# A change to a kernel

A Trainium2 kernel in raw Bass. Each change is traced through the code before it is run; then its result is given, and at the end why.

## The inputs

From the reference program:

~~~python
D_MODEL = 1024
BATCH = 1
SEQ = 512
DEPTH = 2
DEC_BATCH = 1
DEC_SEQ = 32
PAST_LEN = 512
CHUNK = 64
Q_BLOCK = 128
N_EVEN = (DEPTH + 1) // 2
N_ODD = DEPTH // 2
A_WIDTH = D_MODEL // 2
A_QK_DIM = 64
A_V_DIM = 2 * A_QK_DIM
A_HEADS = A_WIDTH // A_V_DIM
B_WIDTH = D_MODEL // 2
B_DK = 128
B_HEADS = B_WIDTH // B_DK
B_DV = B_WIDTH // B_HEADS
C_WIDTH = D_MODEL
C_DK = 128
C_DV = 128
C_HEADS = C_WIDTH // C_DK
CONV_W = 4
D_FF = 2816
EVEN_PROJ = 3 * A_WIDTH + 4 * B_WIDTH
ODD_PROJ = 4 * C_WIDTH + 2 * C_HEADS
NORM_EPS = 1e-6
DIFF_NORM_EPS = 1e-5
kernel_name = 'hybrid_streaming_encoder_step'
~~~

The reference program's inputs, by name, type and shape:

~~~text
x_prompt: float32 [1, 512, 1024]
x_sample: float32 [1, 32, 1024]
cache_attn_k: float32 [1, 1, 512, 4, 2, 64]
cache_attn_v: float32 [1, 1, 512, 4, 128]
state_hgrn: float32 [1, 1, 4, 128, 128]
state_delta: float32 [1, 1, 8, 128, 128]
cache_conv: float32 [1, 1, 3, 3072]
ffn1_norm: float32 [2, 1024]
ffn1_w_in: float32 [2, 1024, 5632]
ffn1_w_out: float32 [2, 2816, 1024]
mix_norm: float32 [2, 1024]
ffn2_norm: float32 [2, 1024]
ffn2_w_in: float32 [2, 1024, 5632]
ffn2_w_out: float32 [2, 2816, 1024]
even_w_in: float32 [1, 1024, 3584]
diff_lambda: float32 [1, 4, 64]
diff_norm: float32 [1, 128]
hgrn_lb_logits: float32 [2, 512]
hgrn_norm: float32 [1, 128]
even_w_out: float32 [1, 1024, 1024]
odd_w_in: float32 [1, 1024, 4112]
conv_w: float32 [1, 4, 3072]
delta_A_log: float32 [1, 8]
delta_dt_bias: float32 [1, 8]
delta_norm: float32 [1, 128]
odd_w_out: float32 [1, 1024, 1024]
final_norm: float32 [1024]
~~~

## The kernel

This version passes the check below. Parts that the changes do not touch are left out, as marked.

~~~python
import math
from contextlib import ExitStack
import numpy as np
import concourse.bass as bass
from concourse import mybir
F32 = mybir.dt.float32
F32R = mybir.dt.float32r
I32 = mybir.dt.int32
ACT = mybir.ActivationFunctionType
ALU = mybir.AluOpType
AX_X = mybir.AxisListType.X
ds = bass.ds
P = 128
D = 1024
KT = D // P
SEQ = 512
DEC = 32
T = SEQ + DEC
TOKENS = (slice(0, 288), slice(288, T))
PCOLS = (slice(224, 512), slice(0, T - 288))
PAT = 224
# ... lines 22 to 26 left out
PLAIN_PARTS = ((0, 8),)
TH = T // 2
KH = KT // 2
# ... lines 30 to 36 left out
NB = SEQ // BLK
# ... lines 38 to 47 left out
        self.sem = ctx.enter_context(nc.semaphore(name))
        self.credit = credit
    def at(self, count):
        value = count + self.credit
        return max(value, 0) if isinstance(value, int) else value
# ... lines 53 to 56 left out
        self.sem, self.credit = sem, credit
# ... lines 58 to 99 left out
        self.nc, self.at, self.end = nc, start, end
# ... lines 101 to 106 left out
def program(nc, io, stop_after=None):
    with ExitStack() as ctx:
        build(nc, ctx, io)
def build(nc, ctx, io):
# ... lines 111 to 130 left out
    eps = sb("eps", [P, 2])
# ... lines 132 to 135 left out
    ps = ctx.enter_context(nc.psum_tensor("ps", [P, 8, 512], F32))
# ... lines 137 to 141 left out
    def rows_split(dve, row, done):
        r = row.shape[0]
# ... lines 144 to 152 stand in the diff
    base = Overlay(nc, (nc.sbuf_base + 31) // 32 * 32, top)
# ... lines 154 to 156 left out
    sample_at.end = base.at
# ... lines 158 to 254 left out
    dgate = gate_at.buf("dgate", [P, KT, T])
# ... lines 256 to 281 left out
    sprompt = both(dv_blk, "sprompt")
# ... lines 283 to 285 left out
    touch = dw_.buf("touch", [P, 8])
    tri_s = sample_at.buf("tri_s", [P, P])
    causal_s = sample_at.buf("causal_s", [P, P])
    (sW, sBT, sBl, sX, sU, sZ, sEg, sKn, sRt, sR, sV, sO, sSq) = [sample_at.buf(f"s{i}", [P, 2, P]) for i in range(13)]
# ... lines 290 to 395 left out
    hg_turn = sig("hg_turn")
    hg_og = sig("hg_og")
    hg_hi = sig("hg_hi")
# ... lines 399 to 435 left out
    dl_nat = sig("dl_nat")
# ... lines 437 to 453 left out
    dl_orc = again(hg_rec, NB + 1)
    dl_on = again(hg_on, NB + 1)
    dl_ot = again(hg_turn, NB + 1)
    dl_og = again(hg_og, NB + 1)
    dl_hi = again(hg_hi, NB + 1)
    dl_lo = again(hg_lo, NB + 1)
    dl_up = sig("dl_up")
    dl_s = sig("dl_s")
    dl_stored = sig("dl_stored")
# ... lines 463 to 465 left out
    sm_dve = again(cols_ready, 2)
    sm_scaled = again(lam_psum, 1)
# ... lines 468 to 478 left out
    U_ODD = 21
# ... lines 480 to 482 left out
        def __init__(self, f, at, kind, pair, s=0, part=0):
# ... lines 484 to 526 left out
    def entry(op):
        e = op_entry[op]
        flat = lambda w: w[e // 4][:].rearrange("p k n -> p (k n)")[:, (e % 4) * KH * P:(e % 4 + 1) * KH * P]
# ... lines 530 to 541 left out
    def split_hi(act, u, slot, kt=KT):
# ... lines 543 to 547 left out
    def split_lo(dve, u, slot, kt=KT):
# ... lines 549 to 564 left out
    def tile(buf, m):
        return buf[:, m, :] if isinstance(m, int) else buf[:, ds(m, 1), :].rearrange("p a t -> p (a t)")
# ... lines 567 to 632 left out
    def op_split_hi(act, u, i):
        op, slot = u.op + i, u.raw % 2
# ... lines 635 to 643 left out
    def op_split_lo(dve, u, i):
        op, nk = u.op + i, block_nk(u, i)
        hi, lo = entry(op)
# ... lines 647 to 863 left out
    def weight_sum_dve(dve, u, k):
        if u.kind != "seven":
            return
        s, slot, out = u.seven, u.raw % 2, sums_of(u)
# ... lines 868 to 884 left out
    def ffn_lead_dve(dve, f, n):
        g0, units, c0 = 2 * LEAD_PAIRS * f, ffns[f], U_FFN[f]
        def gate(j, c):
# ... lines 888 to 894 left out
            nc.vector.tensor_tensor(two(gbuf[c][:]), halves(c), two(rstd[:]), ALU.mult).then_inc(gate_scaled.sem, 1)
# ... lines 896 to 1028 left out
    def ffn_seven_dve(dve, u):
        before, pair, outs, side = ffns[u.f][u.at - 1], u.seven // 2, outs_before[u.seven], u.seven % 2
# ... lines 1031 to 1069 left out
    def ffn_mid_dve(dve, u):
        before, v = ffns[u.f][u.at - 1], ffns[u.f][u.at + 1]
# ... lines 1072 to 1094 left out
    def ffn_last_dve(dve, u, n, next_unit, final):
        f, q = u.f, u.pair
        before = ffns[f][u.at - 1]
# ... lines 1098 to 1128 left out
    def out_pe(pe, u0, o, parts, rh, rl, n, src_ready, between=None, jj0=0):
        for jj in range(jj0, 2):
            for q in range(2):
                for i, (k0, k1) in enumerate(parts):
                    step = q * len(parts) + i
                    u = u0 + 2 * len(parts) * jj + step
                    slot = step % 2
# ... lines 1136 to 1151 left out
                    for c in range(2):
                        if i == 0:
                            pe.wait_ge(x_ready.sem, x_ready.at(8 * n + 4 * jj + 2 * q + c - 3))
# ... lines 1155 to 1161 left out
    def hgrn_part(pe, slot, rh, rl):
        for b in range(2):
            pe.wait_ge(hg_lo.sem, hg_lo.at(3 if b == 0 else 5))
            for c in range(2):
                for k in range(KT // 2, KT):
                    w_hi, w_lo = wh[slot][:, k, c * P:(c + 1) * P], wl[slot][:, k, c * P:(c + 1) * P]
                    for a, (w, r) in enumerate(((w_hi, rh), (w_hi, rl), (w_lo, rh))):
                        last = nc.tensor.matmul(ps[:, 2 * c + b, PCOLS[b]], w, r[:, k, TOKENS[b]],
# ... lines 1170 to 1172 left out
    def out_act(act, u0, parts, n, end, split_made=False):
        final = end
        def pair(jj, q, end):
            for i in range(len(parts)):
                step = q * len(parts) + i
                if not (end and q == 1 and i == len(parts) - 1) and not (split_made and jj == 0 and q == 0):
                    split_hi(act, u0 + 2 * len(parts) * jj + step + 1, (step + 1) % 2, next_kt(parts, i))
            for c in range(2):
                feed_act(act, n, 4 * jj + 2 * q + c, c, not final)
# ... lines 1182 to 1188 stand in the diff
                step = q * len(parts) + i
                if not (end and q == 1 and i == len(parts) - 1) and not (split_made and jj == 0 and q == 0):
                    split_lo(dve, u0 + 2 * len(parts) * jj + step + 1, (step + 1) % 2, next_kt(parts, i))
            for c in range(2):
                m = 4 * jj + 2 * q + c
                if c == 0:
# ... lines 1195 to 1201 stand in the diff
                    m = 4 * jj + 2 * q + c
                    dve.wait_ge(x_ready.sem, x_ready.at(8 * n + m + 1))
                    nc.vector.tensor_scalar(yt[:, m, :], x[:, m, :], gain(6, m), None, ALU.mult).then_inc(y_scaled.sem, 1)
            else:
                for c in range(2):
                    feed_dve(dve, n, 4 * jj + 2 * q + c)
        for jj in range(2):
            for q in range(2):
                pair(jj, q, end and jj == 1)
# ... lines 1211 to 1221 left out
    def stream(sp, u, slot, dst, src):
        raw_free(sp, raw_index(u))
        sp.dma_start(dst, src).then_inc(raw_loaded[slot].sem, 16)
    def stream_ffn(sp, f, w_in, w_out):
        wi = w_in.rearrange("(k p) n -> p k n", p=P)
        wo = w_out.rearrange("(k p) n -> p k n", p=P)
        for u in ffns[f]:
            slot = u.raw % 2
# ... lines 1230 to 1239 left out
            sp.dma_start(dst, src).then_inc(raw_loaded[slot].sem, 16)
# ... lines 1241 to 1272 left out
    def att_act_steps(act, h):
# ... lines 1274 to 1295 left out
        def first():
# ... lines 1297 to 1300 left out
            nc.scalar.activation(qdec[64:P, DEC:2 * DEC], att[64:P, h, SEQ:T], ACT.Copy).then_inc(qd_ready.sem, 1)
# ... lines 1302 to 1316 left out
        def second():
# ... lines 1318 to 1322 left out
            nc.scalar.activation(att[:, h, 0:SEQ], ps[:, 7, :], ACT.Copy).then_inc(o_copied.sem, 1)
            copy_pt(4)
            act.wait_ge(tr_psum.sem, tr_psum.at(TR * h + TR))
            nc.scalar.activation(att[:, h, SEQ:T], ps[:, 6, 0:DEC], ACT.Copy).then_inc(tr_copied.sem, 1)
# ... lines 1327 to 1330 left out
    def att_dve_steps(dve, h, evac):
# ... lines 1332 to 1338 left out
        def softmax_in(b):
# ... lines 1340 to 1345 left out
            if b == NB:
                for i, (lo, hi) in enumerate(((0, PAST), (PAST, PAST + DEC))):
                    nc.vector.scalar_tensor_tensor(out=scd[:, lo:hi], in0=alibi_dec[:, lo:hi], scalar=slopes[0:2 * DEC, h:h + 1],
                                                   in1=ps[0:2 * DEC, 4 + i, 0:hi - lo], op0=ALU.mult, op1=ALU.add).then_inc(biased.sem, 1)
# ... lines 1350 to 1401 left out
    def att_pe_steps(pe, h):
# ... lines 1403 to 1416 left out
        def sample_kv():
            bank6(2)
            nc.tensor.transpose(ps[0:DEC, 6, 0:P], ks[:, SEQ:T], ident[:])
            nc.tensor.transpose(ps[0:DEC, 6, P:2 * P], vs[:, SEQ:T], ident[:]).then_inc(tr_psum.sem, 1)
# ... lines 1421 to 1426 left out
        def scores(b):
            pe.wait_ge(biased.sem, biased.at(10 * h + 2 * b))
            if b == NB:
# ... lines 1430 to 1432 left out
                nc.tensor.matmul(ps[0:2 * DEC, 5, 0:DEC], qdec[:], ks[:, SEQ:T], start=True, stop=True).then_inc(sc_psum.sem, 1)
# ... lines 1434 to 1594 left out
        for at in range(0, P, 32):
# ... lines 1596 to 1657 left out
    class HChain:
# ... lines 1659 to 1669 left out
        def rows(self):
            return hon[0:DEC] if self.a == SAMPLE else self.tokens(hb, 8)
# ... lines 1672 to 1676 left out
        def bank(self, i, m, rows=None):
            return ps[0:rows or self.n, i, 0:HEADS * m].rearrange("p (h t) -> p h t", h=HEADS)
        def halves(self, buf, half):
            return buf.rearrange("p h (x two f) -> p h x two f", two=2, f=half)
# ... lines 1681 to 1701 left out
    def hgrn_act(act):
# ... lines 1703 to 1714 left out
        def root(hg):
# ... lines 1716 to 1739 left out
    def hgrn_dve(dve):
# ... lines 1741 to 1790 left out
        def scale(hg):
# ... lines 1792 to 1917 left out
    def odd_proj_pe(pe, n):
# ... lines 1919 to 1959 left out
        for v in range(16):
            s = v % 2
            pe.wait_ge(lo_done.sem, lo_done.at(U_ODD + v + 1))
# ... lines 1963 to 2006 left out
    def gates_act_exp(act):
        act.wait_ge(gt.sem, gt.at(3))
        nc.scalar.activation(gz[:, :, :, 2], gz[:, :, :, 1], ACT.Exp)
        nc.scalar.activation(nexpa[:], adt[:, 0:8], ACT.Exp).then_inc(gta.sem, 1)
# ... lines 2011 to 2026 left out
        for at in range(0, P, 32):
# ... lines 2028 to 2032 left out
    def gates_dve_row(dve):
        dve.wait_ge(ab_psum.sem, ab_psum.at(1))
        nc.vector.tensor_tensor(two(gate_row), halves(3), two(rstd[:]), ALU.mult).then_inc(ab_row.sem, 1)
# ... lines 2036 to 2067 left out
    def conv_dve(dve, n):
        def tile_ready(i):
            if i % 2 == 0:
                dve.wait_ge(proj_c0.sem, proj_c0.at(I_ODD // 2 + i // 2 + 1))
            else:
                dve.wait_ge(unit_done.sem, unit_done.at(U_ODD + i // 2 + 1))
        def conv_tile(i):
# ... lines 2075 to 2077 left out
            flat = ps[:, 2 * p:2 * p + 2, :].rearrange("p a n -> p (a n)")
            nc.vector.tensor_tensor(pre[c][:, 3:3 + SEQ], flat[:, PAT:PAT + SEQ], rstd[:, 0:SEQ], ALU.mult)
            nc.vector.tensor_copy(pre[c][:, 3 + SEQ:6 + SEQ], cols[:, 7 * KT + 4 + 7 * i:7 * KT + 7 + 7 * i])
            nc.vector.tensor_tensor(pre[c][:, 6 + SEQ:PADT], flat[:, PAT + SEQ:PAT + T], rstd[:, SEQ:T], ALU.mult).then_inc(proj_out.sem, 1)
# ... lines 2082 to 2092 left out
        def unit_norm(p):
            i = L2_ORDER[p]
            dve.wait_ge(l2_wide.sem, l2_wide.at(p + 1))
            nc.vector.scalar_tensor_tensor(out=two(db[:, i, :]), in0=halves(side_banks(p)), scalar=P ** -0.5 if i < 8 else 1.0,
                                           in1=two(db[:, i, :]), op0=ALU.mult, op1=ALU.mult).then_inc(l2_done.sem, 1)
        def gate_tile(i):
            tile_ready(i)
            nc.vector.tensor_tensor(two(dgate[:, i - 24, :]), halves(odd_banks(i)), two(rstd[:]), ALU.mult).then_inc(proj_out.sem, 1)
# ... lines 2101 to 2140 left out
    def conv_act(act, n):
        def conv_silu(i):
            act.wait_ge(tap.sem, tap.at(3 * i + 3))
            nc.scalar.activation(db[:, i, 0:SEQ], cacc[i % 2][:, 0:SEQ], ACT.Silu)
            nc.scalar.activation(db[:, i, SEQ:T], cacc[i % 2][:, SEQ + 3:SEQ + 3 + DEC], ACT.Silu).then_inc(conv_done.sem, 1)
# ... lines 2146 to 2149 left out
        def first_tap(i):
            act.wait_ge(proj_out.sem, proj_out.at(I_ODD + i + 1))
            nc.scalar.activation(cacc[i % 2][:], pre[i % 2][:, 0:PADT - 3], ACT.Copy,
                                 scale=cols[:, 7 * KT + 7 * i:7 * KT + 7 * i + 1]).then_inc(tap0.sem, 1)
        def gate_silu(i):
            act.wait_ge(proj_out.sem, proj_out.at(I_ODD + i + 1))
            nc.scalar.activation(dgate[:, i - 24, :], dgate[:, i - 24, :], ACT.Silu).then_inc(gate_done.sem, 1)
# ... lines 2157 to 2162 left out
        for v in range(16):
# ... lines 2164 to 2180 left out
            if v == 10:
                act.wait_ge(l2_psum.sem, l2_psum.at(8))
                nc.scalar.activation(two(l2r), halves(3, 16), ACT.Sqrt, scale=1.0, bias=eps[0:16, 0:1]).then_inc(l2_rt.sem, 1)
# ... lines 2184 to 2192 left out
    class DBlock:
        def __init__(self, b):
            self.b, self.dec = b, b == NB
            self.n = DEC if self.dec else BLK
            self.levels = DEC_LEVELS if self.dec else LEVELS
            self.state = sdec if self.dec else sprompt
        def e(self, g):
# ... lines 2200 to 2205 stand in the diff
            return 2 * (LEVELS - 2) * self.b + 2 * (l - 2) + g + 1
        def lez(self, l, g):
            return 2 * (LEVELS - 1) * self.b + 2 * (l - 1) + g + 1
        def leu(self, l, g):
            return 2 * (LEVELS - 1) * self.b + 2 * l + g + 1
        def tokens(self, kind, g):
            c0 = 8 * kind + HEADS * g
            return db[:, c0:c0 + HEADS, self.b * BLK:self.b * BLK + self.n]
        def col(self, buf, g, h):
            return buf[0:self.n, self.b, g * HEADS + h:g * HEADS + h + 1]
        def rows(self, kind, g):
            c0, b = 8 * kind + HEADS * g, 0 if self.dec else self.b
            return db[0:self.n, c0:c0 + HEADS, b * BLK:(b + 1) * BLK]
        def heads(self, buf, g):
            return buf[:, HEADS * g:HEADS * g + HEADS, self.b * BLK:self.b * BLK + self.n]
        def cols4(self, buf, g):
            return buf[:, self.b, g * HEADS:(g + 1) * HEADS]
    GROUPS = range(2)
    def bank(g, i, n, rows=P):
        return ps[0:rows, 4 * g + i, 0:HEADS * n].rearrange("p (h t) -> p h t", h=HEADS)
    def pairs(buf):
        return buf.rearrange("p (a b) c -> p a b c", b=2)
    def half_banks(g, rows=slice(0, P)):
        return ps[rows, 4 * g:4 * g + 2, 0:P]
    def by_pair(g, rows=slice(0, P)):
        return half_banks(g, rows).rearrange("p b (a c) -> p a b c", a=2)
    def diagonal(buf, r):
        return buf[64 * r:64 * r + 64, :, 64 * r:64 * r + 64]
    SPLIT = (slice(0, 64), slice(64, P))
    ODD_GAIN = cols[:, G3 + 2:G3 + 3]
    def onorm_root(act, dp):
        act.wait_ge(dl_oss.sem, dl_oss.at(dp.e(1)))
        nc.scalar.activation(ort[0:dp.n, dp.b, :], oss[0:dp.n, dp.b, :], ACT.Sqrt, scale=1.0 / P,
                             bias=eps[0:dp.n, 0:1]).then_inc(dl_ort.sem, 1)
    def onorm_hi(act, dp, g):
        act.wait_ge(dl_og.sem, dl_og.at(dp.e(g)))
        nc.scalar.activation(dp.heads(mixh, g), gst[g][:, :, 0:dp.n], ACT.Copy, scale=ODD_GAIN).then_inc(dl_hi.sem, 1)
# ... lines 2243 to 2255 stand in the diff
    def onorm_lo(dve, dp, g):
        dve.wait_ge(dl_hi.sem, dl_hi.at(dp.e(g)))
# ... lines 2258 to 2264 stand in the diff
            ins = nc.tensor.transpose(onorm_bank(dp, g)[:, h, :], dp.rows(2, g)[:, h, :], ident[:])
        ins.then_inc(dl_ot.sem, 1)
    SM_PSUM = {name: i + 1 for i, name in enumerate(
        ("gam", "kk", "b0", "z1", "x1", "z2", "x2", "z3", "x3", "z4", "x4", "ks", "rt", "v", "o", "up0", "up1", "ss"))}
    SM_ACT = {name: i + 1 for i, name in enumerate(
# ... lines 2270 to 2280 stand in the diff
    def after_psum(eng, name):
        eng.wait_ge(sm_psum.sem, sm_psum.at(SM_PSUM[name]))
    def after_act(eng, name):
        eng.wait_ge(sm_act.sem, sm_act.at(SM_ACT[name]))
    def after_dve(eng, name):
        eng.wait_ge(sm_dve.sem, sm_dve.at(SM_DVE[name]))
    def sbank(i, part):
        return ps[:, 3 + 4 * i, 256 * part:256 * part + 256].rearrange("p (g t) -> p g t", g=2)
    def sample_tokens(kind):
        return db[:, 8 * kind:8 * kind + 8, SEQ:T]
    def by_head(buf):
        return buf[:].rearrange("p g (h t) -> p (g h) t", h=HEADS)
    def sample_pe(pe, step):
# ... lines 2294 to 2298 left out
        if step == "gam":
            pe.wait_ge(sm_tables.sem, sm_tables.at(32))
            pe.wait_ge(dl_nat.sem, dl_nat.at(1))
# ... lines 2302 to 2305 left out
        if step == "kk":
            pe.wait_ge(sm_scaled.sem, sm_scaled.at(1))
            pe.wait_ge(dl_nat.sem, dl_nat.at(2))
# ... lines 2309 to 2320 left out
        if step in ("z1", "z2", "z3", "z4"):
# ... lines 2322 to 2331 left out
        if step in ("x1", "x2", "x3", "x4"):
# ... lines 2333 to 2336 left out
            if step == "x4":
                pe.wait_ge(dl_nat.sem, dl_nat.at(4))
# ... lines 2339 to 2341 left out
        if step == "ks":
            after_dve(pe, "x4")
            pe.wait_ge(dl_state_in.sem, dl_state_in.at(32))
            pe.wait_ge(sm_scaled.sem, sm_scaled.at(2))
# ... lines 2346 to 2370 left out
        if step == "ss":
# ... lines 2372 to 2374 left out
            nc.tensor.matmul(sbank(1, 1), ones[:], sSq[:], start=True, stop=True).then_inc(sm_psum.sem, 1)
    def sample_act(act, step):
        if step == "gam":
            after_dve(act, "pre")
            nc.scalar.activation(sEg[:], sbank(0, 0), ACT.Exp).then_inc(sm_act.sem, 1)
            for g in GROUPS:
                ins = nc.scalar.activation(sW[:, g, :], sW[:, g, :], ACT.Exp, bias=sngam[:, g:g + 1])
            ins.then_inc(sm_act.sem, 1)
            nc.scalar.activation(scoef[:], scoef[:], ACT.Exp).then_inc(sm_act.sem, 1)
        if step == "b0":
            after_psum(act, "b0")
            after_act(act, "kc")
            for g in GROUPS:
                ins = nc.scalar.activation(sKn[:, g, :], sbank(1, 1)[:, g, :], ACT.Copy, scale=scoef[:, g:g + 1])
            ins.then_inc(sm_act.sem, 1)
        if step in ("z2", "z3", "z4"):
            after_psum(act, step)
            nc.scalar.activation(sU[:], sbank(0, 0), ACT.Copy).then_inc(sm_act.sem, 1)
            nc.scalar.activation(sZ[:], sbank(1, 0), ACT.Copy).then_inc(sm_act.sem, 1)
        if step == "ks":
            after_psum(act, "ks")
            nc.scalar.activation(sU[:], sbank(0, 0), ACT.Copy).then_inc(sm_act.sem, 1)
        if step == "rt":
            after_psum(act, "rt")
            nc.scalar.activation(sR[:], sbank(1, 0), ACT.Copy).then_inc(sm_act.sem, 1)
        if step == "v":
            after_psum(act, "v")
            nc.scalar.activation(sV[:], sbank(0, 0), ACT.Copy).then_inc(sm_act.sem, 1)
        if step == "o":
            after_psum(act, "o")
            nc.scalar.activation(sO[:], sbank(1, 0), ACT.Copy).then_inc(sm_act.sem, 1)
            nc.scalar.activation(sSq[:], sbank(1, 0), ACT.Square).then_inc(sm_act.sem, 1)
        if step == "ss":
            after_psum(act, "ss")
            nc.scalar.activation(sSq[:], sbank(1, 1), ACT.Copy).then_inc(sm_act.sem, 1)
        if step == "root":
# ... lines 2411 to 2417 stand in the diff
        nc.vector.memset(shead[:], 0.0).then_inc(sm_packed.sem, 1)
        dve.wait_ge(sm_packed.sem, sm_packed.at(1))
        for h in range(HEADS):
            rows = slice(DEC * h, DEC * h + DEC)
            nc.vector.memset(shead[rows, h:h + 1], 1.0)
            nc.vector.tensor_copy(sgate[rows, :], gcol[0:DEC, NB, h:8:HEADS])
            ins = nc.vector.tensor_copy(sngam[rows, :], ngamc[0:DEC, NB, h:8:HEADS])
        ins.then_inc(sm_dve.sem, 1)
    def sample_dve(dve, step):
        def level_mask(l):
            return dlev[:, l:l + 1, :].broadcast_to([P, 2, P])
        def pad(g):
            nc.vector.tensor_tensor(sPad[:], sV[:, g, :].unsqueeze(1).broadcast_to([P, HEADS, P]),
                                    shead[:].unsqueeze(2).broadcast_to([P, HEADS, P]), ALU.mult).then_inc(sm_dve.sem, 1)
        def state(g):
# ... lines 2433 to 2436 left out
            ins.then_inc(sm_dve.sem, 1)
        eye = ident[:].unsqueeze(1).broadcast_to([P, 2, P])
        if step == "gam":
            after_psum(dve, "gam")
            nc.vector.tensor_tensor(sW[:], sbank(0, 0), causal_s[:].unsqueeze(1).broadcast_to([P, 2, P]), ALU.add)
            for h in range(HEADS):
                rows = slice(DEC * h, DEC * h + DEC)
                ins = nc.vector.tensor_tensor(scoef[rows, :], sbank(0, 0)[rows, :, DEC * h + DEC - 1], sngam[rows, :], ALU.add)
            ins.then_inc(sm_dve.sem, 1)
        if step == "kk":
            after_psum(dve, "kk")
            after_act(dve, "w")
            nc.vector.tensor_tensor(sBT[:], sbank(1, 0), sW[:], ALU.mult).then_inc(sm_dve.sem, 1)
            nc.vector.tensor_tensor(sW[:], sbank(1, 1), sW[:], ALU.mult).then_inc(sm_dve.sem, 1)
            after_dve(dve, "bt")
            nc.vector.tensor_tensor(sBl[:], sBT[:], level_mask(0), ALU.mult).then_inc(sm_dve.sem, 1)
            after_dve(dve, "b0")
            nc.vector.tensor_tensor(sU[:], eye, sBl[:], ALU.subtract).then_inc(sm_dve.sem, 1)
        if step == "b0":
            after_psum(dve, "b0")
            nc.vector.tensor_tensor(sX[:], eye, sbank(0, 0), ALU.subtract).then_inc(sm_dve.sem, 1)
        if step == "z1":
            after_psum(dve, "z1")
            nc.vector.tensor_tensor(sZ[:], sbank(1, 0), level_mask(1), ALU.mult).then_inc(sm_dve.sem, 1)
        if step in ("x1", "x2", "x3", "x4"):
            l = int(step[1])
            after_psum(dve, step)
            nc.vector.tensor_tensor(sX[:], sX[:], sbank(1, 0), ALU.subtract).then_inc(sm_dve.sem, 1)
            if l < 4:
                after_psum(dve, "b0" if l == 1 else f"z{l}")
                nc.vector.tensor_tensor(sBl[:], sBT[:], level_mask(l + 1), ALU.mult).then_inc(sm_dve.sem, 1)
        if step == "ks":
            after_psum(dve, "ks")
            nc.vector.tensor_tensor(by_head(sRt), sample_tokens(2), sbank(1, 0).rearrange("p g (h t) -> p (g h) t", h=HEADS),
                                    ALU.subtract).then_inc(sm_dve.sem, 1)
        if step == "v":
            after_act(dve, "v")
# ... lines 2474 to 2478 left out
            pad(1)
# ... lines 2480 to 2492 stand in the diff
                                           op0=ALU.mult, op1=ALU.subtract).then_inc(sm_dve.sem, 1)
    def sample_keys(pool):
        pool.wait_ge(unit_done.sem, unit_done.at(U_ODD + 16))
        nc.gpsimd.tensor_copy(by_head(sK), sample_tokens(1)).then_inc(sm_scaled.sem, 1)
    def sample_scale(pool):
        after_act(pool, "eg")
        after_psum(pool, "b0")
# ... lines 2500 to 2505 stand in the diff
            act.wait_ge(dl_w1.sem, dl_w1.at(dl.e(g)))
            for h in range(HEADS):
                nc.scalar.activation(dW[g][0:n, h, 0:n], dW[g][0:n, h, 0:n], ACT.Exp, bias=dl.col(ngamc, g, h))
            nc.scalar.activation(kcoef[g][0:n, :], kcoef[g][0:n, :], ACT.Exp).then_inc(dl_w2.sem, 1)
# ... lines 2510 to 2512 left out
        for g in GROUPS:
            act.wait_ge(dl_gam.sem, dl_gam.at(dl.e(g)))
            act.wait_ge(dl_s.sem, dl_s.at(dl.before(g)))
            act.wait_ge(dl_kq.sem, dl_kq.at(dl.before(g)))
            nc.scalar.activation(egam[g][:, :, 0:n], bank(g, 2, n), ACT.Exp).then_inc(dl_eg.sem, 1)
        for g in GROUPS:
            act.wait_ge(dl_kt.sem, dl_kt.at(dl.e(g)))
            act.wait_ge(dl_w2.sem, dl_w2.at(dl.e(g)))
# ... lines 2521 to 2527 stand in the diff
            nc.scalar.activation(dU[g][:, 0:heads, :], bank(g, 2, P)[:, 0:heads, :], ACT.Copy).then_inc(dl_uc.sem, 1)
# ... lines 2529 to 2534 left out
        for l in range(1, dl.levels):
# ... lines 2536 to 2555 stand in the diff
            act.wait_ge(dl_o.sem, dl_o.at(dl.e(g)))
            nc.scalar.activation(dl.rows(2, g), bank(g, 1, P, n), ACT.Copy).then_inc(dl_oc.sem, 1)
            act.wait_ge(dl_oc.sem, dl_oc.at(dl.e(g)))
            act.wait_ge(dl_ks.sem, dl_ks.at(dl.e(g)))
            nc.scalar.activation(dl.rows(1, g), dl.rows(2, g), ACT.Square).then_inc(dl_osq.sem, 1)
    def delta_pool(pool, dl):
# ... lines 2562 to 2581 left out
        for l in range(4, dl.levels):
            for g in GROUPS:
                mask(l, g)
    def delta_dve(dve, dl, dp):
        n = dl.n
        for g in GROUPS:
            dve.wait_ge(dl_gam.sem, dl_gam.at(dl.e(g)))
# ... lines 2589 to 2594 stand in the diff
            nc.vector.tensor_tensor(dBT[g][0:n, :, 0:n], bank(g, 0, n, n), dW[g][0:n, :, 0:n], ALU.mult).then_inc(dl_bt.sem, 1)
        def level0(g):
# ... lines 2597 to 2612 left out
        level0(1)
        for g in GROUPS:
# ... lines 2615 to 2621 stand in the diff
                                    half_banks(g).rearrange("p r (a c) -> p r a c", a=2),
                                    dsmall[:, 0:1, :].unsqueeze(1).broadcast_to([P, 2, 2, 64]), ALU.mult).then_inc(dl_zm.sem, 1)
        for l in range(1, dl.levels):
            if l == dl.levels - 1:
                for g in GROUPS:
# ... lines 2627 to 2637 stand in the diff
                if l < LEVELS - 2:
                    nc.vector.tensor_tensor(pairs(dX[g][:]), pairs(dX[g][:]), by_pair(g), ALU.subtract).then_inc(dl_xu.sem, 1)
                else:
# ... lines 2641 to 2653 stand in the diff
            sample_dve(dve, sample_step(dl.b, l, "b"))
        for g in GROUPS:
# ... lines 2656 to 2661 stand in the diff
            for h in range(HEADS):
                ins = nc.vector.scalar_tensor_tensor(out=dl.state[g][:, h, :], in0=dl.state[g][:, h, :], scalar=egam[g][:, h, n - 1:n],
                                                     in1=bank(g, 2, P)[:, h, :], op0=ALU.mult, op1=ALU.add)
            ins.then_inc(dl_s.sem, 1)
            onorm_sum(dve, dl, g)
# ... lines 2667 to 2672 stand in the diff
                ins = nc.tensor.matmul(bank(g, 2, n)[:, h, :], dl.col(gcol, g, h).broadcast_to([n, P]), tri[0:n, 0:n], start=True, stop=True)
            ins.then_inc(dl_gam.sem, 1)
        for g in GROUPS:
            pe.wait_ge(dl_v.sem, dl_v.at(dl.before(g)))
            pe.wait_ge(dl_oc.sem, dl_oc.at(dl.before(g)))
            for h in range(HEADS):
                nc.tensor.matmul(bank(g, 0, n, n)[:, h, :], dl.tokens(1, g)[:, h, :], dl.tokens(1, g)[:, h, :], start=True, stop=True)
# ... lines 2680 to 2688 stand in the diff
        for g in GROUPS:
# ... lines 2690 to 2697 left out
            ins.then_inc(dl_z.sem, 1)
# ... lines 2699 to 2708 stand in the diff
                    ins = nc.tensor.transpose(bank(g, 2, P)[:, h, :], dXn[g][:, h, :], ident[:])
# ... lines 2710 to 2713 left out
        for l in range(1, dl.levels - 1):
# ... lines 2715 to 2728 left out
            for g in GROUPS:
# ... lines 2730 to 2734 left out
                for a in range(2):
                    for r in range(2):
                        for b in range(2):
# ... lines 2738 to 2745 stand in the diff
            transpose_x(l - 1, g)
# ... lines 2747 to 2779 left out
    def odd_act(act, n):
# ... lines 2781 to 2784 left out
        act.wait_ge(unit_done.sem, unit_done.at(U_ODD + 16))
# ... lines 2786 to 2791 left out
        for b in range(NB):
            delta_act(act, DBlock(b), DBlock(b - 1) if b else None)
            if b == 2:
# ... lines 2795 to 2807 stand in the diff
        dve.wait_ge(dl_tables.sem, dl_tables.at(32))
        dve.wait_ge(gate_done.sem, gate_done.at(8))
# ... lines 2810 to 2820 stand in the diff
            if i > 1:
# ... lines 2822 to 2827 left out
        pool.wait_ge(l2_done.sem, l2_done.at(16))
# ... lines 2829 to 2839 stand in the diff
        pool.wait_ge(raw_loaded[1].sem, raw_loaded[1].at(8 * (raw_index(u) - 1) + 16))
# ... lines 2841 to 2845 left out
    def odd_pe(pe, n):
        odd_proj_pe(pe, n)
        pe.wait_ge(proj_out.sem, proj_out.at(I_ODD + 32))
        pe.wait_ge(l2_done.sem, l2_done.at(16))
# ... lines 2850 to 2865 stand in the diff
            pe.wait_ge(dl_s.sem, dl_s.at(last.e(q)))
# ... lines 2867 to 2869 left out
            if q == 0:
                for g in GROUPS:
                    onorm_turn(pe, last, g)
        for q in range(2):
            pe.wait_ge(dl_oc.sem, dl_oc.at(last.e(q)))
            pe.wait_ge(dl_og.sem, dl_og.at(last.e(q)))
            pe.wait_ge(dl_lo.sem, dl_lo.at(2 * NB))
            after_dve(pe, "lo")
# ... lines 2878 to 2952 left out
    def output_pe(pe, n):
        def rows(b, r):
            for m in range(KT):
                ins = nc.tensor.transpose(ps[0:r, 2 * (b % 3) + m // 4, (m % 4) * P:(m % 4 + 1) * P],
                                          yt[:, m, b * P:b * P + r], ident[:])
            ins.then_inc(y_psum.sem, 1)
# ... lines 2959 to 2978 left out
    def output_act(act, n):
        act.wait_ge(ssq_psum.sem, ssq_psum.at(n + 1))
        nc.scalar.activation(ycol[:, 0:NB], ps[:, 6, 0:NB], ACT.Sqrt, scale=1.0 / D, bias=eps[:, 0:1])
        nc.scalar.activation(ycol[0:DEC, NB:NB + 1], ps[0:DEC, 6, NB:NB + 1], ACT.Sqrt, scale=1.0 / D,
                             bias=eps[0:DEC, 0:1]).then_inc(rms_ready.sem, 1)
        act.wait_ge(rstd_ready.sem, rstd_ready.at(n + 1))
        for i, (b, r) in enumerate(YB[0::2]):
            act.wait_ge(y_psum.sem, y_psum.at(b + 1))
            nc.scalar.activation(yout[b][0:r, :].rearrange("p (a n) -> p a n", a=2), y_banks(b, r), ACT.Copy,
                                 scale=ycol[0:r, b:b + 1]).then_inc(y_act.sem, 1)
# ... lines 2989 to 3060 left out
    def _(dve):
        for s in (lo_done, gate_scaled, h_made, proj_out):
            s.credit_by(dve)
        nc.vector.memset(eps[:, 0:1], NORM_EPS)
        nc.vector.memset(eps[:, 1:2], DIFF_EPS)
# ... lines 3066 to 3070 left out
        out_dve(dve, U_EVEN + 14, 0, PLAIN_PARTS, 2, 1.0, False)
# ... lines 3072 to 3078 stand in the diff
    def _(pe):
        for s in (unit_done,):
# ... lines 3081 to 3084 left out
        out_pe(pe, U_EVEN + 14, 0, PLAIN_PARTS, mixh, mixl, 2, lambda e, k: e.wait_ge(att_mixed.sem, att_mixed.at(k + 1)), hgrn_between)
# ... lines 3086 to 3089 left out
        out_pe(pe, U_ODD + 16, 1, PLAIN_PARTS, mixh, dlo, 5, None, jj0=1)
# ... lines 3091 to 3104 left out
    io = {name: nc.dram_tensor(name, a.shape, mybir.dt.from_np(a.dtype), kind="ExternalInput").ap()
          for name, a in arrays.items()}
# ... lines 3107 to 3110 left out
~~~

## The check

Each version is built for the chip and then run in the instruction-level simulator with its race detector on. The run must end, and the outputs must be finite and agree with the reference within bounds. A version can fail by a data race, a semaphore race, a deadlock, NaN or inf, wrong values, a read of memory that it has not written, or a refusal by the build. The simulator fills memory that was never written with NaN and refuses most reads of bytes that still belong to an earlier tile. The race detector takes semaphore waits and drains, with what follows from them, as order. Queue order serves between TensorE's matmuls and transposes, except in the row-tile case below; on another engine it does not order a compute instruction's write after an earlier compute instruction's read, whatever the distance. It also counts as data races, when nothing orders them, two engines on one PSUM bank and 32-partition quadrant, reads included; two matmuls from different row tiles of one tiling mode into one bank and quadrant; and two Pool instructions in which different Q7 cores both read or both write the same 16 partitions, the cores being counted from each operand's start partition. A wait on an engine's compute instruction covers its earlier compute instructions. Most reads of SBUF or PSUM bytes last written under another tensor's name are refused, padding included.

## Change 1, to the kernel above

~~~diff
--- before.py
+++ after.py
@@ -144,9 +144,9 @@
         nc.vector.tensor_copy(row_parts[0:r, :], row).then_inc(done.sem, 1)
         dve.wait_ge(done.sem, done.at(2))
         nc.vector.tensor_tensor(row_parts[64:64 + r, :], row, row_parts[0:r, :].bitcast(F32), ALU.subtract).then_inc(done.sem, 1)
-    def halves(slot, rows=P):
+    def halves(slot, rows=P, at=PAT):
         flat = ps[0:rows, 2 * slot:2 * slot + 2, :].rearrange("p a n -> p (a n)")
-        return two(flat[:, PAT:PAT + T])
+        return two(flat[:, at:at + T])
     def two(ap):
         return ap.rearrange("p (a b) -> p a b", a=2)
     top = nc.sbuf_usable_end
@@ -1182,7 +1182,7 @@
         for jj in range(2):
             for q in range(2):
                 pair(jj, q, end and jj == 1)
-    def out_dve(dve, u0, o, parts, n, scale, end, split_made=False):
+    def out_dve(dve, u0, o, parts, n, scale, end, split_made=False, first_at=PAT):
         final = end
         def pair(jj, q, end):
             for i in range(len(parts)):
@@ -1195,7 +1195,7 @@
                     dve.wait_ge(res_psum.sem, res_psum.at(4 * o + 2 * jj + q + 1))
                 else:
                     dve.wait_ge(unit_done.sem, unit_done.at(u0 + len(parts) * (2 * jj + q + 1)))
-                nc.vector.scalar_tensor_tensor(out=two(tile(x, m)), in0=halves(2 * q + c), scalar=scale,
+                nc.vector.scalar_tensor_tensor(out=two(tile(x, m)), in0=halves(2 * q + c, at=first_at if jj == 0 else PAT), scalar=scale,
                                                in1=two(tile(x, m)), op0=ALU.mult, op1=ALU.add).then_inc(x_ready.sem, 1)
             if final:
                 for c in range(2):
@@ -2200,6 +2200,8 @@
             return 2 * self.b + g + 1
         def before(self, g):
             return self.e(g) - 2
+        def after(self):
+            return DBlock(self.b + 1)
         def lev(self, l, g):
             return 2 * LEVELS * self.b + 2 * l + g + 1
         def lem(self, l, g):
@@ -2243,13 +2245,14 @@
     def onorm_sum(dve, dp, g):
         dve.wait_ge(dl_osq.sem, dl_osq.at(dp.e(g)))
         nc.vector.reduce_sum(oss[0:dp.n, dp.b, HEADS * g:HEADS * g + HEADS], dp.rows(1, g), AX_X).then_inc(dl_oss.sem, 1)
-    def onorm_scale(dve, dp):
+    def onorm_inverse(dve, dp):
         dve.wait_ge(dl_ort.sem, dl_ort.at(dp.b + 1))
         nc.vector.reciprocal(ort[0:dp.n, dp.b, :], ort[0:dp.n, dp.b, :]).then_inc(dl_orc.sem, 1)
-        dve.wait_ge(dl_orc.sem, dl_orc.at(dp.b + 1))
+    def onorm_scale(pool, dp):
+        pool.wait_ge(dl_orc.sem, dl_orc.at(dp.b + 1))
         for g in GROUPS:
             r = ort[0:dp.n, dp.b, HEADS * g:HEADS * g + HEADS].unsqueeze(2).broadcast_to([dp.n, HEADS, BLK])
-            nc.vector.tensor_tensor(dp.rows(2, g), dp.rows(2, g), r, ALU.mult).then_inc(dl_on.sem, 1)
+            nc.gpsimd.tensor_tensor(dp.rows(2, g), dp.rows(2, g), r, ALU.mult).then_inc(dl_on.sem, 1)
     def onorm_gate(dve, dp, g):
         dve.wait_ge(dl_ot.sem, dl_ot.at(dp.e(g)))
         nc.vector.tensor_tensor(gst[g][:, :, 0:dp.n], onorm_bank(dp, g), dp.heads(dgate, g), ALU.mult).then_inc(dl_og.sem, 1)
@@ -2258,7 +2261,7 @@
         nc.vector.scalar_tensor_tensor(out=dp.heads(dlo, g), in0=gst[g][:, :, 0:dp.n], scalar=ODD_GAIN,
                                        in1=dp.heads(mixh, g).bitcast(F32), op0=ALU.mult, op1=ALU.subtract).then_inc(dl_lo.sem, 1)
     def onorm_bank(dp, g):
-        return bank(g, 3, P) if dp.b == NB - 1 else bank(1, 2, P)
+        return bank(g, 1 if dp.b == NB - 1 else 3, P)
     def onorm_turn(pe, dp, g):
         pe.wait_ge(dl_on.sem, dl_on.at(dp.e(g)))
         for h in range(HEADS):
@@ -2270,11 +2273,11 @@
         ("eg", "w", "kc", "kn", "u2", "z2", "u3", "z3", "u4", "z4", "u5", "r", "v", "oc", "sq", "ssc", "root", "hi"))}
     SM_DVE = {name: i + 1 for i, name in enumerate(
         ("pack", "pre", "bt", "qk", "b0", "u0", "x0", "z1", "x1", "bl2", "x2", "bl3", "x3", "bl4", "x4", "rt",
-         "pad0", "st0", "pad1", "st1", "inv", "on", "og", "lo"))}
+         "pad0", "st0", "pad1", "st1", "inv", "lo"))}
     SAMPLE_STEPS = (
         {"2a": "gam", "2b": "kk", "3a": "b0", "3b": "z1", "4a": "x1", "4b": "z2", "5a": "x2", "5b": "z3", "6a": "x3", "6b": "z4"},
         {"2a": "x4", "2b": "ks", "3b": "rt", "4a": "v", "4b": "o", "5b": "ss"},
-        {"1b": "root", "3b": "on", "4b": "hi", "5b": "lo"},
+        {},
         {})
     def sample_step(b, l, half):
         return SAMPLE_STEPS[b].get(f"{l}{half}")
@@ -2411,7 +2414,7 @@
             after_act(act, "ssc")
             nc.scalar.activation(sSq[:], sSq[:], ACT.Sqrt, scale=1.0 / P, bias=eps[:, 0:1]).then_inc(sm_act.sem, 1)
         if step == "hi":
-            after_dve(act, "og")
+            act.wait_ge(sm_scaled.sem, sm_scaled.at(4))
             nc.scalar.activation(mixh[:, :, SEQ:T], by_head(sO), ACT.Copy, scale=ODD_GAIN).then_inc(sm_act.sem, 1)
     def sample_pack(dve):
         dve.wait_ge(gt.sem, gt.at(10))
@@ -2480,13 +2483,9 @@
         if step == "ss":
             after_psum(dve, "up1")
             state(1)
-        if step == "on":
+        if step == "inv":
             after_act(dve, "root")
             nc.vector.reciprocal(sSq[:], sSq[:]).then_inc(sm_dve.sem, 1)
-            after_dve(dve, "inv")
-            nc.vector.tensor_tensor(sO[:], sO[:], sSq[:], ALU.mult).then_inc(sm_dve.sem, 1)
-            after_dve(dve, "on")
-            nc.vector.tensor_tensor(by_head(sO), by_head(sO), dgate[:, :, SEQ:T], ALU.mult).then_inc(sm_dve.sem, 1)
         if step == "lo":
             after_act(dve, "hi")
             nc.vector.scalar_tensor_tensor(out=dlo[:, :, SEQ:T], in0=by_head(sO), scalar=ODD_GAIN, in1=mixh[:, :, SEQ:T].bitcast(F32),
@@ -2500,6 +2499,14 @@
         for kind in range(2):
             ins = nc.gpsimd.tensor_tensor(sample_tokens(kind), sample_tokens(kind), by_head(sEg), ALU.mult)
         ins.then_inc(sm_scaled.sem, 1)
+    def sample_gate(pool):
+        after_dve(pool, "inv")
+        after_act(pool, "oc")
+        nc.gpsimd.tensor_tensor(sO[:], sO[:], sSq[:], ALU.mult).then_inc(sm_scaled.sem, 1)
+        pool.wait_ge(sm_scaled.sem, sm_scaled.at(3))
+        nc.gpsimd.tensor_tensor(by_head(sO), by_head(sO), dgate[:, :, SEQ:T], ALU.mult).then_inc(sm_scaled.sem, 1)
+    def older(dl):
+        return DBlock(dl.b - 2) if dl.b >= 2 else None
     def delta_act(act, dl, dp):
         n = dl.n
         for g in GROUPS:
@@ -2521,7 +2528,6 @@
             for h in range(HEADS):
                 ins = nc.scalar.activation(dkn[g][0:n, h, :], bank(g, 3, P, n)[:, h, :], ACT.Copy, scale=kcoef[g][0:n, h:h + 1])
             ins.then_inc(dl_nat.sem, 1)
-        root, back, hi = 1, 2, 5
         def take_u(l, g):
             act.wait_ge(dl_ut.sem, dl_ut.at(dl.leu(l - 1, g)))
             heads = HEADS if l == LEVELS - 1 else 2
@@ -2536,20 +2542,24 @@
             if l == dl.levels - 1:
                 for g in GROUPS:
                     take_u(l, g)
+                if dp:
+                    onorm_root(act, dp)
+                if dl.b == 1:
+                    sample_act(act, "root")
                 for g in GROUPS:
                     take_z(l, g)
+                if dp and dl.b < NB - 1:
+                    nc.scalar.activation(touch[:, 0:1], eps[:, 0:1], ACT.Exp)
+                if older(dl):
+                    for g in GROUPS:
+                        onorm_hi(act, older(dl), g)
+                if dl.b == 2:
+                    sample_act(act, "hi")
             else:
                 for g in GROUPS:
                     take_u(l, g)
                     if l > 1:
                         take_z(l, g)
-            if dp and l == root:
-                onorm_root(act, dp)
-            if dp and l == back:
-                nc.scalar.activation(touch[:, 0:1], eps[:, 0:1], ACT.Exp)
-            if dp and l == hi:
-                for g in GROUPS:
-                    onorm_hi(act, dp, g)
             for half in "ab":
                 sample_act(act, sample_step(dl.b, l, half))
         for g in GROUPS:
@@ -2589,6 +2599,9 @@
             dve.wait_ge(dl_nat.sem, dl_nat.at(dl.before(g)))
             nc.vector.tensor_tensor(dW[g][0:n, :, 0:n], bank(g, 2, n, n), causal[0:n, 0:n].unsqueeze(1).broadcast_to([n, HEADS, n]), ALU.add)
             nc.vector.tensor_tensor(kcoef[g][0:n, :], bank(g, 2, n, n)[:, :, n - 1], dl.cols4(ngamc, g)[0:n], ALU.add).then_inc(dl_w1.sem, 1)
+        if older(dl):
+            for g in GROUPS:
+                onorm_gate(dve, older(dl), g)
         def strict(g):
             dve.wait_ge(dl_w2.sem, dl_w2.at(dl.e(g)))
             dve.wait_ge(dl_kk.sem, dl_kk.at(dl.e(g)))
@@ -2615,7 +2628,6 @@
             nc.vector.tensor_tensor(dW[g][:], bank(g, 1, P), dW[g][:], ALU.mult).then_inc(dl_qk.sem, 1)
         first_x(0)
         first_x(1)
-        scale, gates, los = 2, (3, 4), (5, 6)
         for g in GROUPS:
             dve.wait_ge(dl_z.sem, dl_z.at(dl.lev(1, g)))
             nc.vector.tensor_tensor(pairs(dZ[g][:, 0:2, :].rearrange("p r (a c) -> p (r a) c", a=2)),
@@ -2627,11 +2639,11 @@
                     dve.wait_ge(dl_ks.sem, dl_ks.at(dl.e(g)))
                     dve.wait_ge(dl_vn.sem, dl_vn.at(dl.e(g)))
                     nc.vector.tensor_tensor(dr[g][:], dvn[g][:], bank(g, 1, P), ALU.subtract).then_inc(dl_r.sem, 1)
+                if dp:
+                    onorm_inverse(dve, dp)
             sample_dve(dve, sample_step(dl.b, l, "a"))
             for g in GROUPS:
                 if l == dl.levels - 1:
-                    if dp and l == los[g]:
-                        onorm_lo(dve, dp, g)
                     continue
                 dve.wait_ge(dl_xz.sem, dl_xz.at(dl.lez(l, g)))
                 dve.wait_ge(dl_xu.sem, dl_xu.at(dl.lev(l - 1, g)))
@@ -2641,13 +2653,7 @@
                     for r in range(2):
                         ins = nc.vector.tensor_tensor(pairs(diagonal(dXn[g], r)), pairs(dX[g][SPLIT[r]]), by_pair(g, SPLIT[r]), ALU.subtract)
                     ins.then_inc(dl_xu.sem, 1)
-            if dp and l == scale:
-                onorm_scale(dve, dp)
             for g in GROUPS:
-                if dp and l == gates[g]:
-                    onorm_gate(dve, dp, g)
-                if dp and l == los[g] and l < dl.levels - 1:
-                    onorm_lo(dve, dp, g)
                 if l == dl.levels - 1:
                     dve.wait_ge(dl_xz.sem, dl_xz.at(dl.lez(l, g)))
                     nc.vector.tensor_copy(dr[g][0:n], bank(g, 0, P, n)).then_inc(dl_xu.sem, 1)
@@ -2656,6 +2662,11 @@
             dve.wait_ge(dl_vp.sem, dl_vp.at(dl.e(g)))
             dve.wait_ge(dl_zc.sem, dl_zc.at(dl.lem(dl.levels - 1, g)))
             nc.vector.tensor_tensor(dvv[g][0:n], dZ[g][0:n], bank(g, 0, P, n), ALU.subtract).then_inc(dl_v.sem, 1)
+        if older(dl):
+            for g in GROUPS:
+                onorm_lo(dve, older(dl), g)
+        if dl.b in (1, 2):
+            sample_dve(dve, ("inv", "lo")[dl.b - 1])
         for g in GROUPS:
             dve.wait_ge(dl_up.sem, dl_up.at(dl.e(g)))
             dve.wait_ge(dl_eg.sem, dl_eg.at(dl.e(g)))
@@ -2667,6 +2678,13 @@
     def delta_pe(pe, dl, dp):
         n = dl.n
         for g in GROUPS:
+            if g == 1 and older(dl):
+                if dl.b == 2:
+                    after_act(pe, "ssc")
+                    after_dve(pe, "st1")
+                for i in GROUPS:
+                    pe.wait_ge(dl_nat.sem, dl_nat.at(dl.before(i)))
+                    onorm_turn(pe, older(dl), i)
             pe.wait_ge(gt.sem, gt.at(8))
             pe.wait_ge(dl_s.sem, dl_s.at(dl.before(g)))
             for h in range(HEADS):
@@ -2680,9 +2698,11 @@
                 ins = nc.tensor.matmul(bank(g, 1, n, n)[:, h, :], dl.tokens(1, g)[:, h, :], dl.tokens(0, g)[:, h, :], start=True, stop=True)
             ins.then_inc(dl_kk.sem, 1)
         for g in GROUPS:
-            if dl.b in (1, 2):
-                after_act(pe, ("z4", "ssc")[dl.b - 1])
-                after_dve(pe, ("bl4", "st1")[dl.b - 1])
+            if dl.b == 1:
+                after_act(pe, "z4")
+                after_dve(pe, "bl4")
+            if older(dl):
+                pe.wait_ge(dl_og.sem, dl_og.at(older(dl).e(g)))
             for h in range(HEADS):
                 ins = nc.tensor.transpose(bank(g, 3, P, n)[:, h, :], dl.tokens(2, g)[:, h, :], ident[:])
             ins.then_inc(dl_vt.sem, 1)
@@ -2699,10 +2719,6 @@
         def transpose_x(l, g):
             if l == 0:
                 pe.wait_ge(dl_eg.sem, dl_eg.at(dl.e(g)))
-            if dp and l == 3 and g == 1:
-                pe.wait_ge(dl_og.sem, dl_og.at(dp.e(0)))
-            if dp and l == 4 and g == 1:
-                pe.wait_ge(dl_og.sem, dl_og.at(dp.e(1)))
             pe.wait_ge(dl_xu.sem, dl_xu.at(dl.lev(l, g)))
             if l == LEVELS - 2:
                 for h in range(HEADS):
@@ -2738,8 +2754,6 @@
                             ins = nc.tensor.matmul(ps[SPLIT[r], 4 * g + b, 64 * a:64 * a + 64], dU[g][SPLIT[b], a, SPLIT[r]],
                                                    dZ[g][SPLIT[b], r, 64 * a:64 * a + 64], start=True, stop=True)
                 ins.then_inc(dl_xz.sem, 1)
-            if dp and l in (3, 4):
-                onorm_turn(pe, dp, l - 3)
             sample_pe(pe, sample_step(dl.b, l, "b"))
         l = dl.levels - 1
         for g in GROUPS:
@@ -2795,13 +2809,14 @@
                 after_dve(act, "st1")
                 for g in GROUPS:
                     act.dma_start(io["delta_sample"][0, 0].rearrange("h d e -> d h e")[:, 4 * g:4 * g + 4, :], sdec[g][:]).then_inc(dl_stored.sem, 16)
-        act.wait_ge(dl_s.sem, dl_s.at(2 * NB))
-        for g in GROUPS:
-            act.dma_start(io["delta_prompt"][0, 0].rearrange("h d e -> d h e")[:, 4 * g:4 * g + 4, :], sprompt[g][:]).then_inc(dl_stored.sem, 16)
         last = DBlock(NB - 1)
         onorm_root(act, last)
         for g in GROUPS:
+            onorm_hi(act, older(last).after(), g)
+        for g in GROUPS:
             onorm_hi(act, last, g)
+        for g in GROUPS:
+            act.dma_start(io["delta_prompt"][0, 0].rearrange("h d e -> d h e")[:, 4 * g:4 * g + 4, :], sprompt[g][:]).then_inc(dl_stored.sem, 16)
         act.wait_ge(dl_stored.sem, dl_stored.at(64))
     def odd_dve(dve, n):
         conv_dve(dve, n)
@@ -2810,11 +2825,13 @@
         for b in range(NB):
             delta_dve(dve, DBlock(b), DBlock(b - 1) if b else None)
         last = DBlock(NB - 1)
-        onorm_scale(dve, last)
-        for g in GROUPS:
-            onorm_gate(dve, last, g)
-        for g in GROUPS:
-            onorm_lo(dve, last, g)
+        onorm_inverse(dve, last)
+        for dp in (DBlock(NB - 2), last):
+            for g in GROUPS:
+                onorm_gate(dve, dp, g)
+        for dp in (DBlock(NB - 2), last):
+            for g in GROUPS:
+                onorm_lo(dve, dp, g)
     def odd_pool(pool):
         for i in range(16):
             pool.wait_ge(conv_done.sem, conv_done.at(i + 1))
@@ -2829,11 +2846,16 @@
         pool.wait_ge(dl_tables.sem, dl_tables.at(32))
         sample_keys(pool)
         for b in range(NB):
+            if b == 2:
+                sample_gate(pool)
             if b == NB - 1:
                 odd_out_split(pool)
             delta_pool(pool, DBlock(b))
             if b == 0:
                 sample_scale(pool)
+            else:
+                onorm_scale(pool, DBlock(b - 1))
+        onorm_scale(pool, DBlock(NB - 1))
     def odd_out_split(pool):
         u = U_ODD + 17
         after_dve(pool, "lo")
@@ -2850,16 +2872,21 @@
         pe.wait_ge(dl_tables.sem, dl_tables.at(32))
         for b in range(NB):
             delta_pe(pe, DBlock(b), DBlock(b - 1) if b else None)
+    OUT_PAT = 256
+    OUT_TOKENS = (slice(0, 256), slice(256, T))
+    OUT_COLS = (slice(256, 512), slice(0, T - 256))
     def odd_out_first(pe):
         last, u0, n = DBlock(NB - 1), U_ODD + 16, 5
         def tile_half(q, c, b):
             for k in range(KT):
                 w_hi, w_lo = wh[q][:, k, c * P:(c + 1) * P], wl[q][:, k, c * P:(c + 1) * P]
                 for a, (w, r) in enumerate(((w_hi, mixh), (w_hi, dlo), (w_lo, mixh))):
-                    ins = nc.tensor.matmul(ps[:, 2 * (2 * q + c) + b, PCOLS[b]], w, r[:, k, TOKENS[b]],
+                    ins = nc.tensor.matmul(ps[:, 2 * (2 * q + c) + b, OUT_COLS[b]], w, r[:, k, OUT_TOKENS[b]],
                                            start=k == 0 and a == 0, stop=k == KT - 1 and a == 2)
             return ins
-        pe.wait_ge(dl_lo.sem, dl_lo.at(2 * (NB - 1)))
+        for g in GROUPS:
+            onorm_turn(pe, DBlock(NB - 2), g)
+        pe.wait_ge(dl_lo.sem, dl_lo.at(2 * (NB - 2)))
         for q in range(2):
             pe.wait_ge(lo_done.sem, lo_done.at(u0 + q + 1))
             pe.wait_ge(dl_v.sem, dl_v.at(last.e(q)))
@@ -3072,7 +3099,7 @@
         ffn_dve(dve, 1, 2, U_FFN[2])
         ffn_dve(dve, 2, 3, U_ODD)
         odd_dve(dve, 4)
-        out_dve(dve, U_ODD + 16, 1, PLAIN_PARTS, 5, 1.0, False, True)
+        out_dve(dve, U_ODD + 16, 1, PLAIN_PARTS, 5, 1.0, False, True, OUT_PAT)
         ffn_dve(dve, 3, 5)
         output_dve(dve, 6)
     @block.tensor
~~~

### Trace

1. The diff in order.
   - `halves` gains `at`. `out_dve` gains `first_at`, used when `jj == 0`.
   - `DBlock.after` is added.
   - `onorm_scale` is split: the reciprocal stays on VectorE as `onorm_inverse`, and the multiply into `dp.rows(2, g)` moves to GpSimd (`dl_on`).
   - `onorm_bank` becomes bank 4g+3, or 4g+1 for the last block.
   - `SM_DVE` loses "on" and "og", and the block-2 sample steps are emptied.
   - `sample_act` "hi" waits `sm_scaled` 4. `sample_gate` on Pool makes increments 3 and 4. `sample_dve` "inv" is cut down.
   - `delta_act`: root of the previous block, then hi of `older(dl)`, at the last level.
   - `delta_dve`: gate of `older` after w1, inverse at the last level, lo of `older` after `dl_v`.
   - The `dl_og` waits move before the v transposes.
   - `odd_act`: the tail adds hi for block NB-2, and the `delta_prompt` DMA moves after it.
   - `odd_dve`: the tail becomes inverse, four gates, four los.
   - `odd_pool`: the scales and `sample_gate` are added.
   - `odd_out_first`: split at token 256, turns of NB-2 added, `dl_lo` wait becomes 2*(NB-2).
   - VectorE's block: `OUT_PAT` is passed.

2. PSUM columns of the first output half. `OUT_COLS` is columns 256..511 of the even bank and 0..287 of the odd one. In the flat pair that is 256..799, exactly `flat[:, 256:256+544]`. Each matmul is at most 288 columns wide and stays inside one bank. For jj = 1, `out_pe` is called with `jj0=1`, and both its matmuls and `out_dve` keep 224. Closed by `at=first_at if jj == 0 else PAT`.

3. Number of blocks. `SAMPLE_STEPS` has four entries and the loop indexes them by `b`, so NB is taken as 4; `BLK` itself is left out. Then `older` gives block 0 in block 2 and block 1 in block 3. The tail must handle blocks 2 and 3, and `older(last).after()` is DBlock(2).

4. Does Pool's scale have its inputs? `pool.wait_ge(dl_orc.sem, dl_orc.at(dp.b + 1))` follows the reciprocal, which follows `dl_ort` on ScalarE. ScalarE issued the Square that reads `rows(2, g)` before that root, and a wait on a compute instruction covers the engine's earlier compute instructions. All operands start at partition 0 and lie in SBUF, so `nc.gpsimd.tensor_tensor` is legal and each core keeps its own partitions. `dl_on` reaches 1..8 in block order, since Pool runs scale(0), scale(1), scale(2), scale(3). Its sem reuses `hg_on`, whose increments come from an earlier phase.

5. Sample chain. ScalarE "ss" at 5b of block 1 gives "ssc", then "root" at the last level of block 1. VectorE issues "st1", then "inv" after `dl_v`. `sample_gate` waits `after_dve(pool, "inv")` and `after_act(pool, "oc")`. The second multiply waits `sm_scaled.at(3)`, so the read of `sO` after its write across instructions is held. ScalarE "hi" waits 4 in block 2; VectorE "lo" follows it; `odd_out_split` waits "lo" at block 3. No cycle appears. `SM_DVE` numbering matches: st1 = 20, inv = 21, lo = 22.

6. PSUM bank 4g+3 in blocks 2 and 3. PE waits `dl_nat.at(dl.before(i))` before `onorm_turn`, so ScalarE's `dkn` reads of the previous block are over. For block 2 it also waits "ssc" and "st1". The next writer, the v transpose, waits `dl_og.at(older(dl).e(g))`, after VectorE's gate read. Closed.

7. Can `gst[g]` be reused from block 2 to block 3? Gate(0) writes it in block 2, ScalarE hi(0) and VectorE lo(0) read it, and gate(1) overwrites it in block 3. Lo(0) is issued after a wait on `dl_hi` and before the VectorE state update that increments `dl_s`. PE waits `dl_s.at(dl.before(g))` for g = 0 before the turns, and gate(1) waits `dl_ot`. That orders gate(1) after both reads. It holds here only because lo of one block precedes gate of the next in VectorE's program.

8. Does the same hold in the tail? VectorE issues, under `for dp in (DBlock(NB - 2), last)`:
   - gate(2,0) writes `gst[0]`, `dl_og` = 5
   - gate(2,1) writes `gst[1]`, `dl_og` = 6
   - gate(3,0) writes `gst[0]`, `dl_og` = 7
   - gate(3,1) writes `gst[1]`, `dl_og` = 8
   - then lo(2,0), lo(2,1), lo(3,0), lo(3,1)

   Every gate's output is `gst[g][:, :, 0:dp.n]`, indexed by group only, so gates of blocks 2 and 3 fill the same bytes. The old tail had gates for one block alone.

9. Is ScalarE's hi(2,g) ordered before gate(3,g)? Hi(2,g) reads `gst[g]` after `dl_og.at(dp.e(g))`, 5 or 6. Gate(3,g) has one printed wait, `dl_ot.at(dp.e(g))`, 7 or 8. That comes from `onorm_turn(pe, last, g)`, which waits `dl_on` 7 or 8 from Pool's scale(3), which waits `dl_orc` 4, which waits `dl_ort` 4 from `onorm_root(act, last)`. In `odd_act` that root is issued before hi(2), so the chain never covers hi(2). PE's other printed waits before that turn are `dl_lo` 4, `lo_done`, `dl_v` and `dl_s`, none of which follows hi(2). Lines 2867 to 2869 are left out. The ScalarE read and VectorE write of `gst[g]` are therefore unordered on the printed lines.

10. What would the values be? Even with a lucky hi(2), VectorE's lo(2,g) is issued after gate(3,g) and reads `gst[g]`, now block 3's product. It writes `dlo` for block 2 as block 3's gated value times gain minus `mixh` of block 2. The sum `mixh + dlo` then yields block 3's activations for tokens 256..383. That is wrong on every schedule.

11. Remaining tail places. Turn(2) uses banks 3 and 7, turn(3) uses banks 1 and 5. The first output half for b = 0 uses banks 0, 2, 4, 6 and reads tokens 0..255, covered by `dl_lo` 4. The b = 1 half waits `dl_og.at(last.e(q))`, 7 or 8, which covers the gates of block 2 as well. The `delta_prompt` DMA lost its `dl_s` wait, but `onorm_root(act, last)` waits `dl_oss` 8, incremented by VectorE after both state updates. No hang: lo(2) needs `dl_hi` 5, which needs only `dl_og` 5.

12. Weighing. One fault stands: the tail gates two blocks into one `gst[g]` before either is consumed. It is an unordered ScalarE read against a VectorE write, which the race detector reports during the run, and behind it lie certain wrong values in `dlo`. The race is met first, so the forecast is a data race on `gst`, with wrong values as the alternative.

Verdict before the run: it fails with a data race (chance of passing: 3 in 100).

### Result

The version failed with a data race.

~~~text
RaceCondition: Single-core race (core 0)
WRITE(gst0_178) without proper synchronization with prior op READ(gst0_178) which is Activation instruction #1579, but this WRITE is only synchronized with Activation instructions through #1578.
Prior Instruction I-4375 : ACT Activation wait:S[hg_og]>=10 out=[dt.float32r@mixh_82_set+256:[[4352, 128], [544, 4], [1, 128]]] in=[dt.float32@gst0_178_set:[[512, 128], [1, 512]], 0, dt.float32@cols_set+234:[[235, 128], [1, 1]], 0] func=ActivationFunctionType.Copy  update:S[hg_hi]++1
Current Instruction I-10777 : DVE TensorTensor wait:S[hg_turn]>=12 out=[dt.float32@gst0_178_set:[[512, 128], [1, 512]]] in=[dt.float32@ps_set+512:[[4096, 128], [1, 512]], dt.float32@dgate_162_set+384:[[4352, 128], [544, 4], [1, 128]]] op=AluOpType.mult  update:S[hg_og]++1
~~~

## Trying a fix

Steps 8 to 10 found it: I-4375 is `onorm_hi(2,0)` (`hg_og` 10, `mixh`+256), I-10777 `onorm_gate(3,0)` (`hg_turn` 12, `dgate`+384), on `gst0`. Block 2's los must precede block 3's gates, with a `dl_lo` wait, since VectorE's queue leaves read-then-write unordered.

~~~diff
--- before.py
+++ after.py
@@ -2830,7 +2830,7 @@
             for g in GROUPS:
                 onorm_gate(dve, dp, g)
-        for dp in (DBlock(NB - 2), last):
             for g in GROUPS:
                 onorm_lo(dve, dp, g)
+            dve.wait_ge(dl_lo.sem, dl_lo.at(dp.e(1)))
     def odd_pool(pool):
         for i in range(16):
~~~

Each lo of block 2 waits `dl_hi` 5 or 6, and the new wait for `dl_lo` 6 puts both readers of `gst` before block 3's gates. No cycle appears: hi(2) needs only `dl_og` 5 and 6, and PE's turn of block 3 needs neither. The run stopped in the tail, so a bank race in the output projection, partly on left-out lines, could still show. That risk is moderate. Chance of passing: 84 in 100.

The patched version passed the check.

The patched version was not run on a chip. The patch cures the fault. It gives up issuing block 3's gates ahead of block 2's los. The loop's second wait, for `dl_lo` 8, guards no printed write to `gst`. "Needs only `dl_og` 5 and 6" names `onorm_hi`'s waits; ScalarE's queue also puts it behind `onorm_root(act, last)`, which waits for `dl_oss` 8. That PE's turn of block 3 "needs neither" rests partly on the left-out lines 2867 to 2869; the patched run met no deadlock.

## Why change 1 failed

The deciding rule is the check's: only semaphore waits and drains, with what follows from them, order two engines. The Trainium skill likewise says the engines are unsynchronized.

Before the change the tail gated one block. ScalarE issued hi(2) and VectorE issued lo(2) inside block 3, both ahead of the chain through `onorm_root(act, last)` and `dl_ort` that the last gates followed.

A chip would be harmed too (not run): whenever hi(2) runs, VectorE's program places lo(2,g) after gate(3,g), so it reads overwritten data.

The trace in hindsight. The forecast was right. Steps 8 and 9 decided it, and the message confirms the pair and block 2 against block 3. Its offsets 256 and 384 and waits 10 and 12 agree with step 3's assumption that NB is 4. Step 9 rested on left-out lines between the `dl_s` wait and the turns; the message shows that nothing there covers hi(2). Its list of PE's other printed waits is incomplete: the turns of block 2 also wait for `dl_on` 5 and 6, which do not follow hi(2) either. Step 11's reason against a hang is too short: lo(2,1) waits for `dl_hi` 6, and both hi(2) stand behind `onorm_root(act, last)` in ScalarE's queue. That root waits only for work that VectorE issues before the tail's gates, so the conclusion stands. The second fault, step 10's lo(2,g) reading block 3's product, is absent from the patched version, where lo(2) precedes gate(3). No run shows those wrong values, because the race stopped it first.

To carry over. When a loop tail is changed to finish two blocks instead of one, check each staging buffer that both blocks share, such as one indexed only by group: every reader of the first block, on each engine, must be ordered before the second block's write, by waits or drains or what follows from them.
